# A change to a kernel

A Trainium2 kernel in raw Bass. Each change is traced through the code before it is run; then its result is given, and at the end why.

## The inputs

From the reference program:

~~~python
D_MODEL = 1024
BATCH = 1
SEQ = 256
DEPTH = 1
NORM_EPS = 1e-6
N_BRANCHES = 4
BRANCH_WIDTH = 512
D_FF = 4 * D_MODEL
Q_BLOCK = 128
DN_HEADS = 4
DN_HEAD_DIM = 128
DN_CONV = 4
DN_CHUNK = 64
MLA_HEADS = 4
MLA_Q_RANK = 256
MLA_KV_RANK = 128
MLA_NOPE = 128
MLA_ROPE = 64
MLA_V = 128
MLA_QK_DIM = MLA_NOPE + MLA_ROPE
ROPE_THETA = 10000.0
SG_GROUPS = 4
SG_GROUP_DIM = 128
SG_CHUNK = 128
FOX_HEADS = 4
FOX_HEAD_DIM = 128
IN_SPLITS = (
    3 * DN_HEADS * DN_HEAD_DIM,
    DN_HEADS * DN_HEAD_DIM,
    DN_HEADS,
    DN_HEADS,
    MLA_Q_RANK,
    MLA_KV_RANK,
    MLA_ROPE,
    SG_GROUPS * SG_GROUP_DIM,
    SG_GROUPS * SG_GROUP_DIM,
    3 * FOX_HEADS * FOX_HEAD_DIM,
    FOX_HEADS,
    N_BRANCHES * D_MODEL,
)
D_IN = sum(IN_SPLITS)
DEPTH_2 = 2
PLE_DIM = 256
N_EVEN = (DEPTH_2 + 1) // 2
N_ODD = DEPTH_2 // 2
SSD_HEADS = 16
SSD_HEAD_DIM = 64
SSD_INNER = SSD_HEADS * SSD_HEAD_DIM
SSD_GROUPS = 2
SSD_HPG = SSD_HEADS // SSD_GROUPS
SSD_STATE = 128
def setup_inputs(seed=0):
    out = dict(first_inputs(seed))
    for name, value in second_inputs(seed + 1).items():
        if name != "x":
            out[name + "_2"] = value
    return out
def setup_inputs(seed=0):
    import zlib
    import numpy as np
    out = dict(_drawn_inputs(seed))
    spreads = {}
    factors = {'mla_q_norm_g': 5.233,
     'mla_kv_norm_g': 3.37,
     'mla_qk_q_g': 5.053,
     'mla_qk_k_g': 5.242,
     'fox_q_norm_g': 4.035,
     'fox_k_norm_g': 4.323,
     'ssd_conv_b_2': 8.0,
     'ssd_d_2': 47.886,
     'ssd_norm_w_2': 200.0,
     'b_qkv_2': 8.0,
     'attn_sinks_2': 8.0,
     'b_o_2': 5.099,
     'b_ple_gate_2': 8.0,
     'dn_a_log': 32.6,
     'sg_v_norm_g': 3.476,
     'dn_dt_bias': 8.0,
     'dn_out_norm_g': 3.189}
    for name, (base, spread) in spreads.items():
        noise = np.random.default_rng([zlib.crc32(name.encode()), seed]).standard_normal(out[name].shape)
        drawn = base * np.exp(spread * noise) if base else spread * noise
        out[name] = jnp.asarray(drawn.astype(out[name].dtype))
    for name, factor in factors.items():
        out[name] = (out[name] * factor).astype(out[name].dtype)
    return out
~~~

## The kernel

This version passes the check below. Parts that the changes do not touch are left out, as marked.

~~~python
from contextlib import ExitStack
import numpy as np
import concourse.bass as bass
from concourse import mybir
F32 = mybir.dt.float32
F32R = mybir.dt.float32r
I32 = mybir.dt.int32
ACT = mybir.ActivationFunctionType
ALU = mybir.AluOpType
AX_X = mybir.AxisListType.X
P = 128
TOK = 256
NT = TOK // P
D = 1024
KD = D // P
BANK = 512
NEG = -1.0e30
DN_H = 4
DH = 128
W = 512
MLA_QR, MLA_KVR, NOPE, ROPE = 256, 128, 128, 64
QK = NOPE + ROPE
DFF = 4096
IN_SIZES = (3 * W, W, DN_H, DN_H, MLA_QR, MLA_KVR, ROPE, W, W, 3 * W, DN_H, 4 * D)
(O_DN, O_Z, O_A, O_B, O_CQ, O_CKV, O_KR, O_SU, O_SV, O_FOX, O_FF, O_GATE) = (
    [sum(IN_SIZES[:i]) for i in range(len(IN_SIZES))])
ABC = O_SU - O_A
SSD_H, SSD_D, SSD_N, SSD_G = 16, 64, 128, 2
XBC = SSD_H * SSD_D + 2 * SSD_G * SSD_N
DFF2 = ((8 * D + 3 * 256 - 1) // (3 * 256)) * 256
KF2 = DFF2 // P
PLE = 256
AH, AKV, AD = 16, 4, 64
M_XBC, M_DT, M_B = D, D + XBC, D + XBC + SSD_H
M_C, M_H = M_B + D, M_B + 2 * D
ALPHA = 4 ** 0.25
UK = 2
RAW = 5
SPLIT = 4
AHEAD = SPLIT - 1
def gemm_plan():
    g = []
    for j, n in enumerate(("dq", "dk", "dv")):
        g.append((n, "w_in", KD, O_DN + j * W, W, "F"))
# ... lines 45 to 51 left out
    def gates(i):
        for c in range(2):
            g.append((f"gate{i}_{c}", "w_in", KD, O_GATE + i * D + c * W, W, "T"))
    def branch(i):
        for c in range(2):
            g.append((f"br{i}_{c}", f"w_branch{i}", 4, c * W, W, "T"))
# ... lines 58 to 80 left out
    for c in range(2):
        for n, o in (("sc", M_C), ("sh", M_H), ("sb", M_B)):
            g.append((f"{n}{c}", "w_in_mix", KD, o + c * W, W, "F"))
    for c in range(2):
        g.append((f"mo{c}", "w_out_mix", 2 * KD, c * W, W, "T"))
    for i in range(2):
        if i == 1:
            for c in range(2):
# ... lines 89 to 100 left out
            g.append((f"pw{i}_{c}", f"w_ple{i}", 2, c * W, W, "T"))
        for c in range(2):
            g.append((f"pg{i}_{c}", f"w_pgate{i}", KD, c * W, W, "T"))
    chunks, units = {}, []
    for n, (name, w, kt, c0, width, mode) in enumerate(g):
        first = len(units)
        for k in range(0, kt, UK):
            units.append((w, k, min(UK, kt - k), c0, width))
        chunks[name] = (n, first, len(units), kt, width, mode)
    return chunks, units
TURNS = (("x1", KD), ("oa", 4), ("cqkv", 3), ("merged", KD), ("x2", KD), ("x3", KD), ("p0", 2), ("y", KD),
         ("x4", KD), ("x5", KD), ("x6", KD), ("p1", 2), ("x7", KD), ("x8", KD))
def turn_plan():
    plan, at = {}, 0
    for name, nf in TURNS:
        n = -(-nf // 2)
        plan[name] = (at, n, nf)
        at += n
    return plan
CONST = {}
# ... lines 121 to 148 left out
CONST_ARRAY = const_table()
HEAD_COLS = CONST["ident"][0] + P
ROWS_A = (("norm1_g", 8), ("mla_q_norm_g", 2), ("mla_kv_norm_g", 1), ("fox_q_norm_g", 1), ("fox_k_norm_g", 1),
          ("dn_conv_w", 48), ("norm2_g", 8))
ROWS_B = (("ssd_conv_w", 48), ("ssd_conv_b", 12), ("sc_conv_w", 24), ("ssd_norm_w", 8), ("b_qk", 10))
HEADS = (("dn_dt_bias", 4), ("dn_a_log", 4), ("fox_f_bias", 4), ("ssd_dt_bias", 16), ("ssd_a_log", 16),
         ("ssd_d", 16), ("attn_sinks", 16))
def starts(table):
    out, at = {}, 0
    for n, k in table:
        out[n] = at
        at += k
    return out, at
def build(nc, a, out):
    chunks, units = gemm_plan()
    turns = turn_plan()
# ... lines 165 to 167 left out
    C = CONST
    ctx = ExitStack()
    with ctx:
        def sb(name, shape, dt=F32, where=None):
            return (where or ctx).enter_context(nc.sbuf_tensor(name, shape, dt))
        def sem(name):
            return ctx.enter_context(nc.semaphore(name))
# ... lines 175 to 177 left out
        X = sb("X", [P, NT, D])
        XThi = sb("XThi", [P, KD, TOK], F32R)
        XTlo = sb("XTlo", [P, KD, TOK], F32R)
# ... lines 181 to 194 left out
        def con(name):
            at, n = C[name]
            return ct[:, at:at + n]
        ident = con("ident")
        ones = con("ones")
        eps6, eps5 = con("eps6"), con("eps5")
        def span(first, last):
            return ct[:, C[first][0]:C[last][0] + C[last][1]]
        def headv(name):
            at = head_at[name]
            return heads[:, at:at + dict(HEADS)[name]]
        def acol(name, j=0):
            return colA[:, rows_a[name] + j:rows_a[name] + j + 1]
        def bcol(name, j=0):
            return colB[:, rows_b[name] + j:rows_b[name] + j + 1]
        attn_neg2 = sb("attn_neg2", [P, 2, 4, 2])
# ... lines 211 to 216 left out
        BRhi = sb("BRhi", [P, 8, TOK], F32R, m1)
        BRlo = sb("BRlo", [P, 8, TOK], F32R, m1)
        zs = sb("zs", [P, NT, W], where=m1)
        abc = sb("abc", [P, NT, ABC], where=m1)
# ... lines 221 to 232 left out
        merged = sb("merged", [P, NT, D], where=m1)
# ... lines 234 to 250 left out
        MQhi = sb("MQhi", [P, 3, TOK], F32R, m1b)
        MQlo = sb("MQlo", [P, 3, TOK], F32R, m1b)
# ... lines 253 to 271 left out
        FFhi = sb("FFhi", [P, DFF // P, TOK], F32R, m2)
        FFlo = sb("FFlo", [P, DFF // P, TOK], F32R, m2)
        XN = sb("XN", [P, NT, D], where=m2)
# ... lines 275 to 277 left out
        PThi = sb("PThi", [P, 2, TOK], F32R)
        PTlo = sb("PTlo", [P, 2, TOK], F32R)
# ... lines 280 to 300 left out
        BYhi = sb("BYhi", [P, 16, TOK], F32R, m3)
        BYlo = sb("BYlo", [P, 16, TOK], F32R, m3)
# ... lines 303 to 316 left out
        Hhi = sb("Hhi", [P, KF2, TOK], F32R, m4)
        Hlo = sb("Hlo", [P, KF2, TOK], F32R, m4)
# ... lines 319 to 331 left out
        av = sb("av", [P, NT, AKV * AD], where=m5)
# ... lines 333 to 351 left out
        acc = ctx.enter_context(nc.psum_tensor("acc", [P, 2, NT, BANK], F32))
        pm = ctx.enter_context(nc.psum_tensor("pm", [P, 4, BANK], F32))
# ... lines 354 to 361 left out
        S = {n: sem(n) for n in names}
        s_raw = [sem(f"s_raw{i}") for i in range(RAW)]
        evac = (S["evac0"], S["evac1"])
        def evac_at(name):
            n = chunks[name][0]
            return evac[n % 2], n // 2 + 1
        def landed(name):
            return chunks[name][2]
        def begun(name, n):
            return chunks[name][1] + n
        def branch_tiles(i):
            at = 4 * (0, 1, 1, 0)[i]
            return slice(at, at + 4)
        def accT(name):
            n, _, _, _, w, _ = chunks[name]
            return acc[:, n % 2, :, 0:w]
        def accF(name):
            n, _, _, _, w, _ = chunks[name]
            return acc[:, n % 2].rearrange("p b (f t) -> p (b f) t", t=TOK)[:, 0:w // P, :]
        GATES = (0, 1, 3, 2)
        def batch_end(b):
            return begun("sh0", 4) + b
        def banks(kv):
            return pm if kv % 2 == 0 else acc[:].rearrange("p a t n -> p (a t) n")
        def level_end(s):
            return begun("fv", s + 2) if s < 3 else begun("sv", s - 2)
        block = ctx.enter_context(nc.Block())
        @block.sync
        def _(sp_):
            sp_.dma_start(X[:], a["x"].rearrange("(t p) d -> p t d", p=P)).then_inc(S["x_in"], 16)
            sp_.dma_start(ct[:, 0:HEAD_COLS], a["consts"][:, 0:HEAD_COLS]).then_inc(S["x_in"], 16)
            for u, (w, k, nk, c0, width) in enumerate(units):
# ... lines 394 to 397 left out
                src = a[w][k * P:(k + nk) * P, c0:c0 + width].rearrange("(k p) n -> p k n", p=P)
                sp_.dma_start(raw[:, u % RAW, 0:nk, 0:width], src).then_inc(s_raw[u % RAW], 16)
            sp_.wait_ge(S["fin"], 1)
            sp_.dma_start(out.rearrange("(t p) d -> p t d", p=P), X[:]).then_inc(S["out_done"], 16)
            sp_.wait_ge(S["out_done"], 16)
        @block.gpsimd
        def _(pool):
            for u, (w, k, nk, c0, width) in enumerate(units):
                pool.wait_ge(S["w_hi"], u + 1)
                nc.gpsimd.tensor_tensor(wlo[:, u % SPLIT, 0:nk, 0:width], raw[:, u % RAW, 0:nk, 0:width],
                                        whi[:, u % SPLIT, 0:nk, 0:width].bitcast(F32),
                                        ALU.subtract).then_inc(S["w_lo"], 1)
        @block.scalar
        def _(act):
            seq = [0]
            def link(ins):
                seq[0] += 1
                ins.then_inc(S["act_seq"], 1)
                act.wait_ge(S["act_seq"], seq[0])
            def fn(out_, in_, func, **k):
                return nc.scalar.activation(out_, in_, func, **k)
            split = [0]
            def high_halves(until):
                while split[0] < min(until, len(units)):
                    u = split[0]
                    w, k, nk, c0, width = units[u]
                    act.wait_ge(s_raw[u % RAW], 16 * (u // RAW + 1))
                    if u >= SPLIT:
                        act.wait_ge(S["w_used"], u - SPLIT + 1)
                    fn(whi[:, u % SPLIT, 0:nk, 0:width], raw[:, u % RAW, 0:nk, 0:width],
                       ACT.Copy).then_inc(S["w_hi"], 1)
                    split[0] += 1
            def ready(name):
                high_halves(landed(name) + AHEAD)
                act.wait_ge(S["w_used"], landed(name))
            def leave(name, out_, func=ACT.Copy):
                ready(name)
                view = accF(name) if chunks[name][5] == "F" else accT(name)
                fn(out_, view, func).then_inc(evac_at(name)[0], 1)
            def turn(name, hi, gain=None):
                g0, n, nf = turns[name]
                for g in range(n):
                    k = min(2, nf - 2 * g)
                    act.wait_ge(S["t_pe"], g0 + g + 1)
                    bank = pm[:, (g0 + g) % 4, 0:k * TOK].rearrange("p (f t) -> p f t", t=TOK)
                    if gain is None:
                        fn(hi[:, 2 * g:2 * g + k, :], bank, ACT.Copy).then_inc(S["t_hi"], 1)
                    else:
                        for f in range(k):
                            last = fn(hi[:, 2 * g + f, :], bank[:, f, :], ACT.Copy, scale=gain(2 * g + f))
                        last.then_inc(S["t_hi"], 1)
            def rstd(out_, in_, n, eps, k=1):
                link(fn(out_, in_, ACT.Ln, scale=1.0 / n, bias=eps))
                return fn(out_, out_, ACT.Exp, scale=-0.5)
# ... lines 452 to 467 left out
            def taps(j, name):
                leave(name, conv_in[:, 4 * j:4 * j + 4, 3:3 + TOK])
            def silu(j):
                act.wait_ge(S["conv"], j + 1)
                return fn(qkv[:, 4 * j:4 * j + 4, :], qkv[:, 4 * j:4 * j + 4, :], ACT.Silu)
            taps(0, "dq")
            taps(1, "dk")
            silu(0)
            taps(2, "dv")
# ... lines 477 to 516 left out
            def gate(i, c):
                if i != GATES[0]:
                    act.wait_ge(*evac_at(f"br{GATES[GATES.index(i) - 1]}_{c}"))
                leave(f"gate{i}_{c}", gt[:, c], ACT.Sigmoid)
            gate(0, 0)
            high_halves(begun("gate0_1", 3) + AHEAD)
            turn("oa", BRhi[:, branch_tiles(0), :])
# ... lines 524 to 606 left out
            act.wait_ge(S["s_m"], 1)
            fn(BRhi[:, branch_tiles(2), :], sm[:], ACT.Copy).then_inc(S["s_hi"], 1)
            gate(2, 0)
            gate(2, 1)
# ... lines 611 to 614 left out
            act.wait_ge(*evac_at("wo1"))
            act.wait_ge(S["t_lo"], turns["merged"][0] + turns["merged"][1])
            for t in range(NT):
                last = fn(XN[:, t, :], X[:, t, :], ACT.Square, accum_out=ss[:, t:t + 1])
# ... lines 619 to 621 left out
            for c in range(DFF // W):
                high_halves(landed(f"f1_{c}") + AHEAD)
                act.wait_ge(S["f1_r"], c + 1)
                if c >= 1:
                    act.wait_ge(S["f1_lo"], c)
                link(fn(f1s[:], f1r[:], ACT.Square))
                fn(FFhi[:, 4 * c:4 * c + 4, :], f1s[:], ACT.Copy).then_inc(S["f1_hi"], 1)
            for c in range(2):
                high_halves(landed(f"f2_{c}") + AHEAD)
            act.wait_ge(*evac_at("f2_1"))
            act.dma_start(pin[:], a["p0"].rearrange("(t p) d -> p t d", p=P)).then_inc(S["p_in"], 16)
            turn("x3", XThi)
            turn("p0", PThi)
# ... lines 635 to 637 left out
            def silu2(j):
                act.wait_ge(S["conv2"], j + 1)
                fn(xbcT[:, 4 * j:4 * j + 4, :], xbcT[:, 4 * j:4 * j + 4, :], ACT.Silu).then_inc(S["silu2"], 1)
# ... lines 641 to 674 left out
            high_halves(begun("sc1", 2) + AHEAD)
            act.wait_ge(S["c_out"], 1)
            fn(BYhi[:, 8:12, :], scv[:], ACT.Copy).then_inc(S["c_hi"], 1)
            high_halves(landed("sh1") + AHEAD)
            turn("y", BYhi[:, 0:8, :], lambda f: bcol("ssd_norm_w", f))
            leave("sc1", scc[:])
            high_halves(landed("sb1") + AHEAD)
            act.wait_ge(S["c_out"], 2)
            fn(BYhi[:, 12:16, :], scv[:], ACT.Copy).then_inc(S["c_hi"], 1)
            def load_rows(i):
                for j, n in enumerate(("ln_mix_g", "ln_mix_b", "ln_ffn_g", "ln_ffn_b", "b_ple_gate")):
                    act.dma_start(lnr[:, j, :], a[f"{n}{i}"].partition_broadcast(P)).then_inc(S["ln_in"], 16)
            act.wait_ge(S["c_lo"], 2)
            load_rows(0)
            for c in range(2):
                high_halves(landed(f"mo{c}") + AHEAD)
            def layer_norm(n):
                act.wait_ge(S["ln_sum"], n + 1)
                rstd(rs[:, 0:NT], moments[:, :, 1], 1, eps5).then_inc(S["ln_rs"], 1)
            layer_norm(0)
            def feed_forward(i):
                turn(("x4", "x7")[i], XThi)
                for c in range(-(-DFF2 // W)):
                    k = 6 * i + c
                    nf = chunks[f"fg{i}_{c}"][4] // P
                    if k:
                        act.wait_ge(S["h_x"], k)
                    leave(f"fg{i}_{c}", sg[:, 0:nf, :], ACT.Silu)
                    high_halves(landed(f"fu{i}_{c}") + AHEAD)
                    act.wait_ge(S["h_x"], k + 1)
                    fn(Hhi[:, 4 * c:4 * c + nf, :], fh[:, 0:nf, :], ACT.Copy).then_inc(S["h_hi"], 1)
                for c in range(2):
                    high_halves(landed(f"fd{i}_{c}") + AHEAD)
                leave(f"pw{i}_0", pwt[:, 0])
                layer_norm(2 * i + 1)
                leave(f"pw{i}_1", pwt[:, 1])
                turn(("x5", "x8")[i], XThi)
                for c in range(2):
                    high_halves(landed(f"pg{i}_{c}") + AHEAD)
                    act.wait_ge(S["g_x"], 2 * i + c + 1)
                    fn(pgt[:], pgt[:], ACT.Sigmoid).then_inc(S["g_s"], 1)
# ... lines 716 to 728 left out
            for f in range(2):
                last = fn(akr[:, f, :], accF("ak")[:, f, :], ACT.Identity, bias=bcol("b_qk", 8 + f))
            last.then_inc(evac_at("ak")[0], 1)
            high_halves(landed("av") + AHEAD)
            for pair in ((0, 1), (2, 3)):
# ... lines 734 to 749 left out
            act.wait_ge(S["a_lo"], 6)
            act.dma_start(pin1[:], a["p1"].rearrange("(t p) d -> p t d", p=P)).then_inc(S["p_in"], 16)
            for c in range(2):
                high_halves(landed(f"ao{c}") + AHEAD)
# ... lines 754 to 757 left out
        def _(v):
            seq = [0]
            V = nc.vector
            def link(ins):
                seq[0] += 1
                ins.then_inc(S["dve_seq"], 1)
                v.wait_ge(S["dve_seq"], seq[0])
            def turn(name, hi, lo, gain=None):
                g0, n, nf = turns[name]
                for g in range(n):
                    k = min(2, nf - 2 * g)
                    v.wait_ge(S["t_hi"], g0 + g + 1)
                    bank = pm[:, (g0 + g) % 4, 0:k * TOK].rearrange("p (f t) -> p f t", t=TOK)
                    if gain is None:
                        V.tensor_tensor(lo[:, 2 * g:2 * g + k, :], bank, hi[:, 2 * g:2 * g + k, :].bitcast(F32),
                                        ALU.subtract).then_inc(S["t_lo"], 1)
                    else:
                        for f in range(k):
                            last = V.scalar_tensor_tensor(
                                out=lo[:, 2 * g + f, :], in0=bank[:, f, :], scalar=gain(2 * g + f),
                                in1=hi[:, 2 * g + f, :].bitcast(F32), op0=ALU.mult, op1=ALU.subtract)
                        last.then_inc(S["t_lo"], 1)
            def softplus_tail(x, y, n):
                z, z2, p, o = (b[:, :, 0:n] for b in (sp_z, sp_z2, sp_p, sp))
# ... lines 782 to 792 left out
            def heads_of(col, n=P):
                return col.rearrange("p t h -> p h t").unsqueeze(3).to_broadcast([P, 4, NT, n])
            def ht(ap):
                return ap.rearrange("p (h t s) -> p h t s", h=4, t=NT)
# ... lines 797 to 915 left out
            turn("oa", BRhi[:, branch_tiles(0), :], BRlo[:, branch_tiles(0), :])
# ... lines 917 to 944 left out
            def merge(i, c):
                v.wait_ge(S["w_used"], landed(f"br{i}_{c}"))
                v.wait_ge(*evac_at(f"gate{i}_{c}"))
                dst = merged[:, :, c * W:(c + 1) * W]
                done = evac_at(f"br{i}_{c}")
                if i == GATES[0]:
                    V.tensor_tensor(dst, accT(f"br{i}_{c}"), gt[:, c], ALU.mult).then_inc(done[0], 1)
                else:
                    V.tensor_tensor(gp[:], accT(f"br{i}_{c}"), gt[:, c], ALU.mult).then_inc(done[0], 1)
                    v.wait_ge(*done)
                    link(V.tensor_tensor(dst, dst, gp[:], ALU.add))
# ... lines 956 to 1079 left out
            for j in range(3):
# ... lines 1081 to 1092 left out
                last.then_inc(S["conv2"], 1)
            v.wait_ge(S["w_used"], landed("dt"))
            V.tensor_tensor(logit[:], accT("dt"), headv("ssd_dt_bias").unsqueeze(1).to_broadcast([P, NT, SSD_H]),
                            ALU.add).then_inc(evac_at("dt")[0], 1)
            v.wait_ge(*evac_at("dt"))
            V.scalar_tensor_tensor(out=sp_y[:], in0=logit[:], scalar=-1.0, in1=logit[:], op0=ALU.mult,
                                   op1=ALU.max).then_inc(S["dt_in"], 1)
# ... lines 1100 to 1109 left out
            def per_head(col, k):
                return col.unsqueeze(col.ndim).to_broadcast(list(col.shape) + [SSD_D])
            def by_head(ap):
                return ap.rearrange("p (h d) -> p h d", d=SSD_D)
# ... lines 1114 to 1128 left out
            def short_input(c):
                v.wait_ge(S["w_used"], landed(f"sh{c}"))
                v.wait_ge(*evac_at(f"sc{c}"))
                V.tensor_tensor(scp[:, :, 2:2 + TOK], accF(f"sh{c}"), scc[:], ALU.mult)\
                    .then_inc(evac_at(f"sh{c}")[0], 1)
            def short_taps(c):
                v.wait_ge(*evac_at(f"sh{c}"))
                for k in range(3):
                    for f in range(4):
                        w = bcol("sc_conv_w", 8 * k + 4 * c + f)
                        if k == 0:
                            last = V.tensor_scalar(scv[:, f, :], scp[:, f, 0:TOK], w, None, ALU.mult)
                        else:
                            last = V.scalar_tensor_tensor(out=scv[:, f, :], in0=scp[:, f, k:k + TOK], scalar=w,
                                                          in1=scv[:, f, :], op0=ALU.mult, op1=ALU.add)
                    link(last)
            def short_output(c):
                v.wait_ge(S["w_used"], landed(f"sb{c}"))
                V.tensor_tensor(scv[:], accF(f"sb{c}"), scv[:], ALU.mult).then_inc(evac_at(f"sb{c}")[0], 1)
                v.wait_ge(*evac_at(f"sb{c}"))
                V.engine_nop().then_inc(S["c_out"], 1)
            def short_low(c):
                v.wait_ge(S["c_hi"], c + 1)
                V.tensor_tensor(BYlo[:, 8 + 4 * c:12 + 4 * c, :], scv[:],
                                BYhi[:, 8 + 4 * c:12 + 4 * c, :].bitcast(F32), ALU.subtract)\
                    .then_inc(S["c_lo"], 1)
            for b in range(4):
                c, g = b // 2, b % 2
# ... lines 1157 to 1165 left out
                V.scalar_tensor_tensor(out=em[:], in0=em[:], scalar=1.0,
                                       in1=cbm[:, 2 * c + g, :].unsqueeze(1).to_broadcast([P, 8, P]),
                                       op0=ALU.min, op1=ALU.mult).then_inc(S["b_m"], 1)
                v.wait_ge(S["b_y"], b + 1)
                y = yd[:, c, g * W:(g + 1) * W]
# ... lines 1171 to 1181 left out
            y4 = yd[:].rearrange("p t (g d) -> p (t g) d", g=2)
            V.tensor_tensor(y4, y4, rs[:, 0:4].unsqueeze(2).to_broadcast([P, 4, W]), ALU.mult).then_inc(S["y_n"], 1)
            short_low(0)
            turn("y", BYhi[:, 0:8, :], BYlo[:, 0:8, :], lambda f: bcol("ssd_norm_w", f))
            short_input(1)
            short_taps(1)
            short_output(1)
            short_low(1)
            def residual(name, c):
                v.wait_ge(S["w_used"], landed(name))
                x = X[:, :, c * W:(c + 1) * W]
                V.scalar_tensor_tensor(out=x, in0=x, scalar=ALPHA, in1=accT(name), op0=ALU.mult, op1=ALU.add)\
                    .then_inc(evac_at(name)[0], 1)
            def layer_norm(n, at, products):
                for c, name in enumerate(products):
                    residual(name, c)
                    v.wait_ge(*evac_at(name))
                    if name[0:2] == "ao":
                        x = X[:, :, c * W:(c + 1) * W]
                        link(V.tensor_tensor(x, x, bo[:, c * W:(c + 1) * W].unsqueeze(1).to_broadcast([P, NT, W]),
                                             ALU.add))
                    for t in range(NT):
                        last = V.bn_stats(stats[:, t, c, :], X[:, t, c * W:(c + 1) * W])
                link(last)
                for t in range(NT):
                    last = V.bn_aggr(moments[:, t, :], stats[:, t].rearrange("p c s -> p (c s)"))
                last.then_inc(S["ln_sum"], 1)
                v.wait_ge(S["ln_sum"], n + 1)
                v.wait_ge(S["ln_in"], 16 * 5 * (n // 2 + 1))
                for t in range(NT):
                    last = V.scalar_tensor_tensor(out=xc[:, t, :], in0=X[:, t, :], scalar=moments[:, t, 0:1],
                                                  in1=lnr[:, at, :], op0=ALU.subtract, op1=ALU.mult)
                link(last)
                v.wait_ge(S["ln_rs"], n + 1)
                for c in range(2):
                    cols = slice(c * W, (c + 1) * W)
                    for t in range(NT):
                        last = V.scalar_tensor_tensor(out=X[:, t, cols], in0=xc[:, t, cols], scalar=rs[:, t:t + 1],
                                                      in1=lnr[:, at + 1, cols], op0=ALU.mult, op1=ALU.add)
                    last.then_inc(S["xh"], 1)
            layer_norm(0, 0, ("mo0", "mo1"))
            def feed_forward(i):
                turn(("x4", "x7")[i], XThi, XTlo)
                for c in range(-(-DFF2 // W)):
                    k = 6 * i + c
                    nf = chunks[f"fg{i}_{c}"][4] // P
                    v.wait_ge(S["w_used"], landed(f"fu{i}_{c}"))
                    v.wait_ge(*evac_at(f"fg{i}_{c}"))
                    if k:
                        v.wait_ge(S["h_lo"], k)
                    V.tensor_tensor(fh[:, 0:nf, :], accF(f"fu{i}_{c}"), sg[:, 0:nf, :], ALU.mult)\
                        .then_inc(evac_at(f"fu{i}_{c}")[0], 1)
                    v.wait_ge(*evac_at(f"fu{i}_{c}"))
                    V.engine_nop().then_inc(S["h_x"], 1)
                    v.wait_ge(S["h_hi"], k + 1)
                    V.tensor_tensor(Hlo[:, 4 * c:4 * c + nf, :], fh[:, 0:nf, :],
                                    Hhi[:, 4 * c:4 * c + nf, :].bitcast(F32), ALU.subtract).then_inc(S["h_lo"], 1)
                layer_norm(2 * i + 1, 2, (f"fd{i}_0", f"fd{i}_1"))
                turn(("x5", "x8")[i], XThi, XTlo)
                for c in range(2):
                    cols = slice(c * W, (c + 1) * W)
                    v.wait_ge(S["w_used"], landed(f"pg{i}_{c}"))
                    V.tensor_tensor(pgt[:], accT(f"pg{i}_{c}"),
                                    lnr[:, 4, cols].unsqueeze(1).to_broadcast([P, NT, W]), ALU.add)\
                        .then_inc(evac_at(f"pg{i}_{c}")[0], 1)
                    v.wait_ge(*evac_at(f"pg{i}_{c}"))
                    V.engine_nop().then_inc(S["g_x"], 1)
                    v.wait_ge(S["g_s"], 2 * i + c + 1)
                    v.wait_ge(*evac_at(f"pw{i}_{c}"))
                    link(V.tensor_tensor(pgt[:], pwt[:, c], pgt[:], ALU.mult))
                    last = V.tensor_tensor(X[:, :, cols], X[:, :, cols], pgt[:], ALU.add)
                    if c == 0:
                        link(last)
                last.then_inc(S["x_end"], 1)
            feed_forward(0)
            turn("x6", XThi, XTlo)
            V.tensor_scalar(nsink[:], headv("attn_sinks"), -1.0, None, ALU.mult)
            v.wait_ge(*evac_at("ak"))
            for kv in range(AKV):
                src = akr[64 * (kv % 2):64 * (kv % 2) + 64, kv // 2, :]
                for half in range(2):
                    last = V.tensor_copy(akd[64 * half:64 * half + 64, kv, :], src)
            v.wait_ge(S["w_used"], landed("av"))
            v.wait_ge(S["q_in"], 32)
            V.tensor_tensor(av[:], accT("av"), bv[:].unsqueeze(1).to_broadcast([P, NT, AKV * AD]), ALU.add)\
                .then_inc(evac_at("av")[0], 1)
            wmask = span("causal1", "causal2").unsqueeze(1).to_broadcast([P, 4, 3 * P])
            for pair in ((0, 1), (2, 3)):
# ... lines 1270 to 1298 left out
        def _(pe):
            T = nc.tensor
            def turn(name, src, norm=None):
                g0, n, nf = turns[name]
                for g in range(n):
                    if norm is not None and g % 2 == 0:
                        pe.wait_ge(S["xh"], 2 * norm + g // 2 + 1)
                    if g0 + g >= 4:
                        pe.wait_ge(S["t_lo"], g0 + g - 3)
                    for f in range(min(2, nf - 2 * g)):
                        for t in range(NT):
                            k = 2 * g + f
                            last = T.transpose(pm[:, (g0 + g) % 4, f * TOK + t * P:f * TOK + (t + 1) * P],
                                               src[:, t, k * P:(k + 1) * P], ident)
                    last.then_inc(S["t_pe"], 1)
            def turned(name):
                pe.wait_ge(S["t_lo"], turns[name][0] + turns[name][1])
            def product(name, hi, lo, start=0, stop=None):
                n, first, end, kt, width, mode = chunks[name]
                if n >= 2 and start == 0:
                    pe.wait_ge(evac[n % 2], n // 2)
                k = UK * start
                for u in range(first + start, end if stop is None else first + stop):
                    pe.wait_ge(S["w_lo"], u + 1)
                    nk = units[u][2]
                    s = u % SPLIT
                    for i in range(nk):
                        wh, wl = whi[:, s, i, 0:width], wlo[:, s, i, 0:width]
                        done = k == kt - 1
                        if mode == "T":
                            for t in range(NT):
                                tok = slice(t * P, (t + 1) * P)
                                o = acc[:, n % 2, t, 0:width]
                                T.matmul(o, hi[:, k, tok], wh, start=k == 0, stop=False)
                                T.matmul(o, hi[:, k, tok], wl, start=False, stop=False)
                                last = T.matmul(o, lo[:, k, tok], wh, start=False, stop=done)
                        else:
                            for f in range(width // P):
                                o = acc[:, n % 2, f // 2, (f % 2) * TOK:(f % 2 + 1) * TOK]
                                fs = slice(f * P, (f + 1) * P)
                                T.matmul(o, wh[:, fs], hi[:, k, :], start=k == 0 and f % 2 == 0, stop=False,
                                         skip_group_check=True)
                                T.matmul(o, wh[:, fs], lo[:, k, :], start=False, stop=False, skip_group_check=True)
                                last = T.matmul(o, wl[:, fs], hi[:, k, :], start=False, stop=done,
                                                skip_group_check=True)
                        k += 1
                    last.then_inc(S["w_used"], 1)
            def mm(o, lhs, rhs, start=True, stop=True, **k):
                return T.matmul(o, lhs, rhs, start=start, stop=stop, **k)
            def flat(i, n=P):
                return pm[:, i // BANK, i % BANK:i % BANK + n]
# ... lines 1350 to 1353 left out
            pe.wait_ge(S["cols"], 2)
            pe.wait_ge(S["xn"], 1)
            turn("x1", XN1)
            turned("x1")
            pe.wait_ge(S["k_in"], 16)
            for name in ("dq", "dk", "dv", "abc", "ff"):
                product(name, XThi, XTlo)
            def from_x(name, start=0, stop=None):
                product(name, XThi, XTlo, start, stop)
# ... lines 1363 to 1427 left out
                def tile(h):
                    return (h * NT + t) * P
# ... lines 1430 to 1450 left out
            pe.wait_ge(S["dn_o"], 1)
            turn("oa", d_o.rearrange("p (t d) -> p t d", t=NT))
            from_x("gate0_1", 3, 4)
            turned("oa")
            def branch(i):
                for c in range(2):
                    product(f"br{i}_{c}", BRhi[:, branch_tiles(i)], BRlo[:, branch_tiles(i)])
            branch(0)
            pe.wait_ge(S["m_cn2"], 1)
            turn("cqkv", cn)
            turned("cqkv")
            for j in range(2):
                product(f"uq{j}", MQhi[:, 0:2], MQlo[:, 0:2])
            for j in range(2):
                product(f"ukv{j}", MQhi[:, 2:3], MQlo[:, 2:3])
            from_x("gate1_0")
            from_x("gate1_1", 0, 2)
            pe.wait_ge(S["m_rope"], 2)
# ... lines 1469 to 1489 left out
            def attention(n, s, pt, vals):
                pe.wait_ge(S["a_p"], n + 1)
                for h in range(4):
                    for j in range(3):
                        last = T.transpose(pm[:, h, j * P:(j + 1) * P], s[:, h, j * P:(j + 1) * P], ident)
                last.then_inc(S["a_pt"], 1)
                pe.wait_ge(S["a_ptc"], n + 1)
                for h in range(4):
                    o = pm[:, h // 2, (h % 2) * TOK:(h % 2 + 1) * TOK]
                    mm(o, vals(0, h), pt[:, h, 0:2 * P], stop=False)
                    last = mm(o[:, P:TOK], vals(1, h), pt[:, h, 2 * P:3 * P], start=False)
                last.then_inc(S["a_o"], 1)
# ... lines 1502 to 1506 left out
            mm(pm[:, 0, 4:8], ones, nlf[:, 0, :], stop=False)
            mm(pm[:, 0, 4:8], con("tri"), nlf[:, 1, :], start=False).then_inc(S["f_cum"], 1)
            for h in range(4):
                row = pm[:, 1 + h // 2, (h % 2) * TOK:(h % 2 + 1) * TOK]
# ... lines 1511 to 1544 left out
            branch(2)
            pe.wait_ge(S["g_done"], 1)
            turn("merged", merged)
            turned("merged")
            for c in range(2):
                product(f"wo{c}", XThi, XTlo)
            pe.wait_ge(S["xn"], 2)
            turn("x2", XN)
            turned("x2")
            for c in range(DFF // W):
                product(f"f1_{c}", XThi, XTlo)
            pe.wait_ge(S["f1_lo"], DFF // W)
            for c in range(2):
                product(f"f2_{c}", FFhi, FFlo)
            for c in range(2):
                pe.wait_ge(*evac_at(f"f2_{c}"))
            turn("x3", X)
            pe.wait_ge(S["p_in"], 16)
            turn("p0", pin)
            turned("p0")
            for name in ("xbc0", "xbc1", "xbc2", "dt", "mz0", "mz1"):
                product(name, XThi, XTlo)
            pe.wait_ge(S["silu2"], 3)
            for c in range(2):
# ... lines 1569 to 1603 left out
            def rows(b):
                c, g = b // 2, b % 2
                if b:
                    pe.wait_ge(S["b_e0"], b)
                for r in range(8):
                    h = 8 * g + r
                    last = mm(flat(r * P), da[:, c, h:h + 1].to_broadcast([P, P]), con("tri"))
                last.then_inc(S["b_row"], 1)
# ... lines 1612 to 1624 left out
            from_x("sb0", 3, 4)
            from_x("sc1")
            from_x("sh1")
            pe.wait_ge(S["y_n"], 1)
            turn("y", yd)
            from_x("sb1")
            turned("y")
            pe.wait_ge(S["c_lo"], 2)
            for c in range(2):
                product(f"mo{c}", BYhi, BYlo)
            def feed_forward(i):
                turn(("x4", "x7")[i], X, norm=2 * i)
                turned(("x4", "x7")[i])
                n = -(-DFF2 // W)
                for c in range(n):
                    product(f"fg{i}_{c}", XThi, XTlo)
                    product(f"fu{i}_{c}", XThi, XTlo)
                pe.wait_ge(S["h_lo"], n * (i + 1))
                for c in range(2):
                    product(f"fd{i}_{c}", Hhi, Hlo)
                for c in range(2):
                    product(f"pw{i}_{c}", PThi, PTlo)
                turn(("x5", "x8")[i], X, norm=2 * i + 1)
                turned(("x5", "x8")[i])
                for c in range(2):
                    product(f"pg{i}_{c}", XThi, XTlo)
            feed_forward(0)
            pe.wait_ge(S["x_end"], 1)
            turn("x6", X)
            turned("x6")
            for name in ("aq0", "aq1", "ak", "av"):
                product(name, XThi, XTlo)
            pe.wait_ge(*evac_at("aq1"))
            pe.wait_ge(*evac_at("ak"))
            pe.wait_ge(*evac_at("av"))
            for pair in ((0, 1), (2, 3)):
                for kv in pair:
# ... lines 1662 to 1691 left out
def kernel(**inputs):
    import concourse.bacc as bacc
    from concourse.bass_utils import run_bass_kernel_spmd
    def flat(name, *shape):
        return np.ascontiguousarray(inputs[name]).reshape(shape)
# ... lines 1697 to 1724 left out
    a = {n: nc.dram_tensor(f"in_{n}", v.shape, mybir.dt.from_np(v.dtype), kind="ExternalInput").ap()
         for n, v in arrays.items()}
    out = nc.dram_tensor("out_x", (TOK, D), F32, kind="ExternalOutput").ap()
# ... lines 1728 to 1731 left out
~~~

## The check

Each version is built for the chip and then run in the instruction-level simulator with its race detector on. The run must end, and the outputs must be finite and agree with the reference within bounds. A version can fail by a data race, a semaphore race, a deadlock, NaN or inf, wrong values, a read of memory that it has not written, or a refusal by the build. The simulator fills memory that was never written with NaN and refuses most reads of bytes that still belong to an earlier tile.

## Change 1, to the kernel above

~~~diff
--- before.py
+++ after.py
@@ -38,6 +38,8 @@
 RAW = 5
 SPLIT = 4
 AHEAD = SPLIT - 1
+PARTIAL = ("mo0a", "mo1a")
+CONTINUED = ("mo0b", "mo1b")
 def gemm_plan():
     g = []
     for j, n in enumerate(("dq", "dk", "dv")):
@@ -81,8 +83,9 @@
     for c in range(2):
         for n, o in (("sc", M_C), ("sh", M_H), ("sb", M_B)):
             g.append((f"{n}{c}", "w_in_mix", KD, o + c * W, W, "F"))
-    for c in range(2):
-        g.append((f"mo{c}", "w_out_mix", 2 * KD, c * W, W, "T"))
+    for part, k0 in (("a", KD), ("b", 0)):
+        for c in range(2):
+            g.append((f"mo{c}{part}", "w_out_mix", KD, c * W, W, "T", k0))
     for i in range(2):
         if i == 1:
             for c in range(2):
@@ -101,12 +104,14 @@
             g.append((f"pw{i}_{c}", f"w_ple{i}", 2, c * W, W, "T"))
         for c in range(2):
             g.append((f"pg{i}_{c}", f"w_pgate{i}", KD, c * W, W, "T"))
-    chunks, units = {}, []
-    for n, (name, w, kt, c0, width, mode) in enumerate(g):
-        first = len(units)
+    chunks, units, left = {}, [], [0, 0]
+    for n, (name, w, kt, c0, width, mode, *k0) in enumerate(g):
+        first, k0 = len(units), k0[0] if k0 else 0
         for k in range(0, kt, UK):
-            units.append((w, k, min(UK, kt - k), c0, width))
-        chunks[name] = (n, first, len(units), kt, width, mode)
+            units.append((w, k0 + k, min(UK, kt - k), c0, width))
+        if name not in PARTIAL:
+            left[n % 2] += 1
+        chunks[name] = (n, first, len(units), kt, width, mode, left[n % 2])
     return chunks, units
 TURNS = (("x1", KD), ("oa", 4), ("cqkv", 3), ("merged", KD), ("x2", KD), ("x3", KD), ("p0", 2), ("y", KD),
          ("x4", KD), ("x5", KD), ("x6", KD), ("p1", 2), ("x7", KD), ("x8", KD))
@@ -363,8 +368,7 @@
         s_raw = [sem(f"s_raw{i}") for i in range(RAW)]
         evac = (S["evac0"], S["evac1"])
         def evac_at(name):
-            n = chunks[name][0]
-            return evac[n % 2], n // 2 + 1
+            return evac[chunks[name][0] % 2], chunks[name][6]
         def landed(name):
             return chunks[name][2]
         def begun(name, n):
@@ -373,10 +377,10 @@
             at = 4 * (0, 1, 1, 0)[i]
             return slice(at, at + 4)
         def accT(name):
-            n, _, _, _, w, _ = chunks[name]
+            n, _, _, _, w, _, _ = chunks[name]
             return acc[:, n % 2, :, 0:w]
         def accF(name):
-            n, _, _, _, w, _ = chunks[name]
+            n, _, _, _, w, _, _ = chunks[name]
             return acc[:, n % 2].rearrange("p b (f t) -> p (b f) t", t=TOK)[:, 0:w // P, :]
         GATES = (0, 1, 3, 2)
         def batch_end(b):
@@ -675,19 +679,20 @@
             high_halves(begun("sc1", 2) + AHEAD)
             act.wait_ge(S["c_out"], 1)
             fn(BYhi[:, 8:12, :], scv[:], ACT.Copy).then_inc(S["c_hi"], 1)
-            high_halves(landed("sh1") + AHEAD)
-            turn("y", BYhi[:, 0:8, :], lambda f: bcol("ssd_norm_w", f))
+            high_halves(begun("sh1", 3) + AHEAD)
             leave("sc1", scc[:])
             high_halves(landed("sb1") + AHEAD)
             act.wait_ge(S["c_out"], 2)
             fn(BYhi[:, 12:16, :], scv[:], ACT.Copy).then_inc(S["c_hi"], 1)
+            high_halves(landed("mo0a") + AHEAD)
+            turn("y", BYhi[:, 0:8, :], lambda f: bcol("ssd_norm_w", f))
             def load_rows(i):
                 for j, n in enumerate(("ln_mix_g", "ln_mix_b", "ln_ffn_g", "ln_ffn_b", "b_ple_gate")):
                     act.dma_start(lnr[:, j, :], a[f"{n}{i}"].partition_broadcast(P)).then_inc(S["ln_in"], 16)
-            act.wait_ge(S["c_lo"], 2)
+            act.wait_ge(S["t_lo"], turns["y"][0] + turns["y"][1])
             load_rows(0)
             for c in range(2):
-                high_halves(landed(f"mo{c}") + AHEAD)
+                high_halves(landed(f"mo{c}b") + AHEAD)
             def layer_norm(n):
                 act.wait_ge(S["ln_sum"], n + 1)
                 rstd(rs[:, 0:NT], moments[:, :, 1], 1, eps5).then_inc(S["ln_rs"], 1)
@@ -1182,11 +1187,11 @@
             y4 = yd[:].rearrange("p t (g d) -> p (t g) d", g=2)
             V.tensor_tensor(y4, y4, rs[:, 0:4].unsqueeze(2).to_broadcast([P, 4, W]), ALU.mult).then_inc(S["y_n"], 1)
             short_low(0)
-            turn("y", BYhi[:, 0:8, :], BYlo[:, 0:8, :], lambda f: bcol("ssd_norm_w", f))
             short_input(1)
             short_taps(1)
             short_output(1)
             short_low(1)
+            turn("y", BYhi[:, 0:8, :], BYlo[:, 0:8, :], lambda f: bcol("ssd_norm_w", f))
             def residual(name, c):
                 v.wait_ge(S["w_used"], landed(name))
                 x = X[:, :, c * W:(c + 1) * W]
@@ -1219,7 +1224,7 @@
                         last = V.scalar_tensor_tensor(out=X[:, t, cols], in0=xc[:, t, cols], scalar=rs[:, t:t + 1],
                                                       in1=lnr[:, at + 1, cols], op0=ALU.mult, op1=ALU.add)
                     last.then_inc(S["xh"], 1)
-            layer_norm(0, 0, ("mo0", "mo1"))
+            layer_norm(0, 0, ("mo0b", "mo1b"))
             def feed_forward(i):
                 turn(("x4", "x7")[i], XThi, XTlo)
                 for c in range(-(-DFF2 // W)):
@@ -1312,31 +1317,35 @@
                                                src[:, t, k * P:(k + 1) * P], ident)
                     last.then_inc(S["t_pe"], 1)
             def turned(name):
-                pe.wait_ge(S["t_lo"], turns[name][0] + turns[name][1])
-            def product(name, hi, lo, start=0, stop=None):
-                n, first, end, kt, width, mode = chunks[name]
-                if n >= 2 and start == 0:
-                    pe.wait_ge(evac[n % 2], n // 2)
+                return lambda j: (S["t_lo"], turns[name][0] + j + 1)
+            def product(name, hi, lo, start=0, stop=None, ready=None):
+                n, first, end, kt, width, mode, left = chunks[name]
+                begins, ends = name not in CONTINUED, name not in PARTIAL
+                before = left - 1 if ends else left
+                if before and begins and start == 0:
+                    pe.wait_ge(evac[n % 2], before)
                 k = UK * start
                 for u in range(first + start, end if stop is None else first + stop):
+                    if ready is not None:
+                        pe.wait_ge(*ready(u - first))
                     pe.wait_ge(S["w_lo"], u + 1)
                     nk = units[u][2]
                     s = u % SPLIT
                     for i in range(nk):
                         wh, wl = whi[:, s, i, 0:width], wlo[:, s, i, 0:width]
-                        done = k == kt - 1
+                        done, opens = ends and k == kt - 1, begins and k == 0
                         if mode == "T":
                             for t in range(NT):
                                 tok = slice(t * P, (t + 1) * P)
                                 o = acc[:, n % 2, t, 0:width]
-                                T.matmul(o, hi[:, k, tok], wh, start=k == 0, stop=False)
+                                T.matmul(o, hi[:, k, tok], wh, start=opens, stop=False)
                                 T.matmul(o, hi[:, k, tok], wl, start=False, stop=False)
                                 last = T.matmul(o, lo[:, k, tok], wh, start=False, stop=done)
                         else:
                             for f in range(width // P):
                                 o = acc[:, n % 2, f // 2, (f % 2) * TOK:(f % 2 + 1) * TOK]
                                 fs = slice(f * P, (f + 1) * P)
-                                T.matmul(o, wh[:, fs], hi[:, k, :], start=k == 0 and f % 2 == 0, stop=False,
+                                T.matmul(o, wh[:, fs], hi[:, k, :], start=opens and f % 2 == 0, stop=False,
                                          skip_group_check=True)
                                 T.matmul(o, wh[:, fs], lo[:, k, :], start=False, stop=False, skip_group_check=True)
                                 last = T.matmul(o, wl[:, fs], hi[:, k, :], start=False, stop=done,
@@ -1354,9 +1363,9 @@
             pe.wait_ge(S["cols"], 2)
             pe.wait_ge(S["xn"], 1)
             turn("x1", XN1)
-            turned("x1")
             pe.wait_ge(S["k_in"], 16)
-            for name in ("dq", "dk", "dv", "abc", "ff"):
+            product("dq", XThi, XTlo, ready=turned("x1"))
+            for name in ("dk", "dv", "abc", "ff"):
                 product(name, XThi, XTlo)
             def from_x(name, start=0, stop=None):
                 product(name, XThi, XTlo, start, stop)
@@ -1451,18 +1460,16 @@
             pe.wait_ge(S["dn_o"], 1)
             turn("oa", d_o.rearrange("p (t d) -> p t d", t=NT))
             from_x("gate0_1", 3, 4)
-            turned("oa")
-            def branch(i):
-                for c in range(2):
-                    product(f"br{i}_{c}", BRhi[:, branch_tiles(i)], BRlo[:, branch_tiles(i)])
-            branch(0)
+            def branch(i, ready=None):
+                product(f"br{i}_0", BRhi[:, branch_tiles(i)], BRlo[:, branch_tiles(i)], ready=ready)
+                product(f"br{i}_1", BRhi[:, branch_tiles(i)], BRlo[:, branch_tiles(i)])
+            branch(0, turned("oa"))
             pe.wait_ge(S["m_cn2"], 1)
             turn("cqkv", cn)
-            turned("cqkv")
-            for j in range(2):
-                product(f"uq{j}", MQhi[:, 0:2], MQlo[:, 0:2])
-            for j in range(2):
-                product(f"ukv{j}", MQhi[:, 2:3], MQlo[:, 2:3])
+            product("uq0", MQhi[:, 0:2], MQlo[:, 0:2], ready=turned("cqkv"))
+            product("uq1", MQhi[:, 0:2], MQlo[:, 0:2])
+            product("ukv0", MQhi[:, 2:3], MQlo[:, 2:3], ready=lambda j: turned("cqkv")(1))
+            product("ukv1", MQhi[:, 2:3], MQlo[:, 2:3])
             from_x("gate1_0")
             from_x("gate1_1", 0, 2)
             pe.wait_ge(S["m_rope"], 2)
@@ -1545,24 +1552,22 @@
             branch(2)
             pe.wait_ge(S["g_done"], 1)
             turn("merged", merged)
-            turned("merged")
-            for c in range(2):
-                product(f"wo{c}", XThi, XTlo)
+            product("wo0", XThi, XTlo, ready=turned("merged"))
+            product("wo1", XThi, XTlo)
             pe.wait_ge(S["xn"], 2)
             turn("x2", XN)
-            turned("x2")
-            for c in range(DFF // W):
+            product("f1_0", XThi, XTlo, ready=turned("x2"))
+            for c in range(1, DFF // W):
                 product(f"f1_{c}", XThi, XTlo)
-            pe.wait_ge(S["f1_lo"], DFF // W)
-            for c in range(2):
-                product(f"f2_{c}", FFhi, FFlo)
+            product("f2_0", FFhi, FFlo, ready=lambda j: (S["f1_lo"], j // 2 + 1))
+            product("f2_1", FFhi, FFlo)
             for c in range(2):
                 pe.wait_ge(*evac_at(f"f2_{c}"))
             turn("x3", X)
             pe.wait_ge(S["p_in"], 16)
             turn("p0", pin)
-            turned("p0")
-            for name in ("xbc0", "xbc1", "xbc2", "dt", "mz0", "mz1"):
+            product("xbc0", XThi, XTlo, ready=turned("x3"))
+            for name in ("xbc1", "xbc2", "dt", "mz0", "mz1"):
                 product(name, XThi, XTlo)
             pe.wait_ge(S["silu2"], 3)
             for c in range(2):
@@ -1625,34 +1630,31 @@
             from_x("sb0", 3, 4)
             from_x("sc1")
             from_x("sh1")
+            from_x("sb1")
+            for c in range(2):
+                product(f"mo{c}a", BYhi[:, KD:], BYlo[:, KD:], ready=lambda j: (S["c_lo"], j // 2 + 1))
             pe.wait_ge(S["y_n"], 1)
             turn("y", yd)
-            from_x("sb1")
-            turned("y")
-            pe.wait_ge(S["c_lo"], 2)
-            for c in range(2):
-                product(f"mo{c}", BYhi, BYlo)
+            product("mo0b", BYhi[:, 0:KD], BYlo[:, 0:KD], ready=turned("y"))
+            product("mo1b", BYhi[:, 0:KD], BYlo[:, 0:KD])
             def feed_forward(i):
                 turn(("x4", "x7")[i], X, norm=2 * i)
-                turned(("x4", "x7")[i])
                 n = -(-DFF2 // W)
                 for c in range(n):
-                    product(f"fg{i}_{c}", XThi, XTlo)
+                    product(f"fg{i}_{c}", XThi, XTlo, ready=None if c else turned(("x4", "x7")[i]))
                     product(f"fu{i}_{c}", XThi, XTlo)
-                pe.wait_ge(S["h_lo"], n * (i + 1))
+                product(f"fd{i}_0", Hhi, Hlo, ready=lambda j: (S["h_lo"], n * i + j // 2 + 1))
+                product(f"fd{i}_1", Hhi, Hlo)
                 for c in range(2):
-                    product(f"fd{i}_{c}", Hhi, Hlo)
-                for c in range(2):
-                    product(f"pw{i}_{c}", PThi, PTlo)
+                    product(f"pw{i}_{c}", PThi, PTlo, ready=lambda j: turned(("p0", "p1")[i])(0))
                 turn(("x5", "x8")[i], X, norm=2 * i + 1)
-                turned(("x5", "x8")[i])
-                for c in range(2):
-                    product(f"pg{i}_{c}", XThi, XTlo)
+                product(f"pg{i}_0", XThi, XTlo, ready=turned(("x5", "x8")[i]))
+                product(f"pg{i}_1", XThi, XTlo)
             feed_forward(0)
             pe.wait_ge(S["x_end"], 1)
             turn("x6", X)
-            turned("x6")
-            for name in ("aq0", "aq1", "ak", "av"):
+            product("aq0", XThi, XTlo, ready=turned("x6"))
+            for name in ("aq1", "ak", "av"):
                 product(name, XThi, XTlo)
             pe.wait_ge(*evac_at("aq1"))
             pe.wait_ge(*evac_at("ak"))
~~~

### Trace

1. Hunks in order.
   - Constants `PARTIAL` and `CONTINUED` name the mix output chunks.
   - `gemm_plan`: `mo0`, `mo1` (kt 16) become `mo0a`, `mo1a`, `mo0b`, `mo1b` (kt 8 each, `k0` 8 then 0). A seventh field `left` counts evacuations per `acc` half.
   - `evac_at`, `accT`, `accF` take the new tuple.
   - ScalarE: the `turn("y")` copies into `BYhi[:, 0:8]` move after the second `c_hi`; `high_halves` targets change; `load_rows(0)` waits on `t_lo`.
   - VectorE: `turn("y")` moves after `short_low(1)`; `layer_norm(0)` uses `mo0b`, `mo1b`.
   - TensorE: `turned` becomes a function of the unit; `product` gets `ready`, `begins`, `ends`.
   - TensorE callers: x1, oa, cqkv, merged, x2, f2, x3, y, x4/x7, fd, pw, x5/x8 and x6 use per-unit waits; `mo{c}a` is placed before `turn("y", yd)`.

2. Evacuation counts. For ordinary chunks `left` rises once per parity, so it equals `n // 2 + 1`, and `before = left - 1` equals the old `n // 2`. Two extra chunks are inserted, so later parities hold. Let sc0 have parity p: sh0 is 1-p, sb0 p, sc1 1-p, sh1 p, sb1 1-p, mo0a p, mo1a 1-p, mo0b p, mo1b 1-p. `mo0a` does not raise `left`, and waits `before = left`, which is sh1's evacuation. `mo0b` has `begins` false and waits for nothing; its `left` is one higher, which `residual` increments. The counts agree.

3. Accumulation across the split. `mo0a` opens with `start` at k 0 and never stops; `mo0b` uses `start=False` and stops at k 7. Does anything clear the written bits in between? `turn("y")` transposes into `pm`, while the products sit in `acc[:, n % 2, t]`, which are other banks. The Trainium skill's PSUM page says a first-matmul flag clears only the bank that holds the output, so the partial sum survives. `mo1a` lies in the other half.

4. Weights and tiles. `mo0a` units carry `k0 + k` = 8, 10, 12, 14 against `BYhi[:, KD:]` index 0..7, which is tiles 8..15. Unit j waits `(S["c_lo"], j // 2 + 1)`: j 0 and 1 read tiles 8..11 after c_lo 1, j 2 and 3 read tiles 12..15 after c_lo 2. `short_low(c)` writes exactly `8 + 4 * c` to `12 + 4 * c`. The rows match.

5. Per-unit `turned`. Turn group g writes tiles 2g and 2g+1, and unit j reads the same two; the wait is `g0 + j + 1`. For x1 the values are 1, 2, 3, 4. `uq0` has one unit and waits group 0; `ukv0` reads `MQhi[:, 2:3]` and waits group 1 through `turned("cqkv")(1)`. For `f2_0`, j 0..15 gives f1_lo 1..8, each f1 chunk filling four tiles, two units. For `fd0_0`, DFF2 is 2816, KF2 is 22, so 11 units and j 10 waits 6; the sixth chunk fills tiles 20 and 21. These hold.

6. p0. `xbc0` now waits only for x3 (groups 16..19), not p0 (group 20, bank 0). `pw{i}` waits `turned(("p0", "p1")[i])(0)`, value 21 for i 0. The next `turn("y")` starts at group 21 in bank 1, and its group 3 (bank 0) waits `t_lo` 21. Other `pm` use follows `silu2` 3, which needs `conv2`, issued by VectorE after its p0 turn; the Trainium skill calls the VectorE queue strict FIFO. No fault is shown.

7. ScalarE before the mix products. Each of these chunks has 4 units. Write F for `begun("mo0a", 0)`, so `landed("sb1")` = F, `landed("mo0a")` = F+4, `landed("mo1a")` = F+8. `AHEAD` is 3. `high_halves(begun("sh1", 3) + AHEAD)` has last unit sh1's first + 5, needing `w_used` of first + 2; TensorE can give that because sb0's evacuation precedes `c_out` 1. Then `leave("sc1", ...)` waits for sc1 and frees the 1-p half for sb1. Does writing `scc` race with `short_input(0)`? sc1 begins only after sh0's evacuation, which is that read's own increment. Closed.

8. Continue. `high_halves(landed("sb1") + AHEAD)` stops at count F+3; its last unit F+2 needs `w_used >= F-1`, which sb1 units supply. VectorE runs `short_input(1)`, taps and output without turn y, giving `c_out` 2. ScalarE copies tiles 12..15 and raises `c_hi` 2; VectorE gives `c_lo` 2. No cycle up to here.

9. Next ScalarE line: `high_halves(landed("mo0a") + AHEAD)`. The loop is `while split[0] < min(until, len(units))` with until = F+7, so units F+3 to F+6 are split. The last, F+6, needs `w_used >= F+3`, three units of mo0a, reachable after c_lo 2. ScalarE then enters `turn("y", ...)` with `w_hi` at F+7.

10. Does TensorE reach `turn("y", yd)` with `w_hi` at F+7? Its order is `for c in range(2): product(f"mo{c}a", ...)`, then `pe.wait_ge(S["y_n"], 1)`, then `turn("y", yd)`. `mo0a` uses units F..F+3. `mo1a` uses F+4, F+5, F+6, F+7. For u = F+7, `pe.wait_ge(S["w_lo"], u + 1)` needs F+8. GpSimd gives that increment only after `pool.wait_ge(S["w_hi"], u + 1)`, that is `w_hi >= F+8`. The only printed writer of `w_hi` is `high_halves`, and ScalarE has issued F+7 of them.

11. Can ScalarE go on? Its turn starts with `act.wait_ge(S["t_pe"], g0 + g + 1)`, g0 = 4+2+2+4+4+4+1 = 21, so 22. TensorE has done groups 0..20, leaving `t_pe` at 21, and raises it only inside `turn("y", yd)`, after mo1a's last unit. The ScalarE `turn` body contains no `high_halves` call. ScalarE waits for TensorE, TensorE for GpSimd, GpSimd for ScalarE: a closed ring.

12. Would another call have split F+7 earlier? Targets before were sc1, sh1 and sb1 based, at most F+3, and the next are `high_halves(landed(f"mo{c}b") + AHEAD)`, after the turn and after `act.wait_ge(S["t_lo"], ...)`. In the former order `landed("sh1") + AHEAD` preceded the turn and TensorE needed only through sh1 before turning y, so no unit was short. Here the last product ahead of the turn is mo1a, needing F+8 against F+7 given.

13. Remaining places. VectorE sits in `turn("y")` on `t_hi` 22 and cannot help. `load_rows(0)` waiting for y's `t_lo` implies `c_lo` 2 by VectorE order. x4/x7 and x6 per-unit waits follow the mapping of step 5. Some lines of `gemm_plan` are left out, but the chunk widths and kt used here are printed.

14. Weighing. Accumulation, counts, tile mapping and the moved reads hold on the printed lines. The ring of steps 9 to 11 depends on no timing: one missing unit split, F+7, on every schedule. Nothing earlier was found that would fail. The forecast is that the run stops at the y turn with ScalarE, GpSimd, TensorE and VectorE all waiting.

Verdict before the run: it deadlocks (chance of passing: 3 in 100).

### Result

The version deadlocked.

~~~text
DeadlockException: Deadlock detected!
simulate(): machine quiescent with 61 timeline(s) still parked — deadlock:
  core 0 I-1334: parked on SemWait { wait: SyncWait { sync_type: semaphore, id: 103, ant_name: Some("w_hi"), wait_mode: sem_ge_imm, wait_value: Some(224), wait_reg: None }, receive_overhead_ns: 35 }
  core 0 I-2748: parked on SemWait { wait: SyncWait { sync_type: semaphore, id: 108, ant_name: Some("t_pe"), wait_mode: sem_ge_imm, wait_value: Some(22), wait_reg: None }, receive_overhead_ns: 8 }
[cut]
~~~

## Trying a fix

Steps 9 to 11 found this ring. I-1334 waits `w_hi` 224, which fits F+8 with F = 216; I-2748 waits `t_pe` 22. The rest is cut. Before `turn("y")`, ScalarE must split unit F+7, mo1a's last; basing that target on `mo1a` supplies it.

~~~diff
--- before.py
+++ after.py
@@ -685,5 +685,5 @@
             act.wait_ge(S["c_out"], 2)
             fn(BYhi[:, 12:16, :], scv[:], ACT.Copy).then_inc(S["c_hi"], 1)
-            high_halves(landed("mo0a") + AHEAD)
+            high_halves(landed("mo1a") + AHEAD)
             turn("y", BYhi[:, 0:8, :], lambda f: bcol("ssd_norm_w", f))
             def load_rows(i):
~~~

The target becomes F+11, covering F+7. Its last unit, F+10, needs `w_used` F+7, which mo1a's third unit gives before TensorE turns y. Both partial products need only `c_lo` 2 and the evacuations of sh1 and sb1, all reachable once `c_hi` 2 is raised. The remaining risk is a fault after this point that the stop hid, perhaps a left-out line still calling `turned`; the printed counts show none. Chance of passing: 88 in 100.

The patched version passed the check.

The run confirms the ring and its cure in the simulator; the patched version was not run on a chip. The patch cures the fault, supplying the missing high half: the waits and splits of units F+7 to F+10 move ahead of the turn, none of them new. It gives up no part of the change. The forecast's "need only `c_lo` 2 and the evacuations" is too narrow: `product` also waits for `w_lo` at every unit. No other printed place shows the slip.

## Why change 1 failed

The rule comes from the code: before ScalarE blocks on a turn, it must have split every unit TensorE consumes ahead of that turn. Before the change, the target from `landed("sh1")` covered the last product ahead of y.

A chip would hang as well, since these are the kernel's own semaphore waits; the Trainium skill's page on debugging hangs lists unsatisfiable waits as a cause. Not run on a chip.

The trace in hindsight. The forecast of a deadlock was right, and steps 9 to 11 decided it.

One sentence of step 13 is false for step 5: it says the chunk widths and kt used are printed, but the plan entries for `uq0`, `ukv0`, `f2_0` and `fd0_0` are in left-out lines. Step 14's "hold on the printed lines" is too wide for the same chunks. Step 2's `n // 2 + 1` holds from `mo0b` on only with the numbers of the former plan; with the new `n`, two higher, `left` is `n // 2`.

Step 6 also rests partly on left-out lines, for the other uses of `pm` and for VectorE's p0 turn. The patched version keeps all the changes that steps 2 to 8 closed, so its pass settles them for the simulator, though no run tested any of those hunks alone. The trace named no second fault.

To carry over. When products are moved ahead of a transpose in a kernel whose ScalarE both splits the weights and copies out the transposes, compare the last unit TensorE consumes before the transpose with the last `high_halves` target ScalarE reaches before it blocks on that transpose.
